# A change to a kernel

A Trainium2 kernel in Tile. Each change is traced through the code before it is run; then its result is given, and at the end why.

## The inputs

From the reference program:

~~~python
D_MODEL = 1024
BATCH = 1
SEQ = 256
DEPTH = 2
CHUNK = 64
Q_BLOCK = 128
ROPE_THETA = 10000.0
EPS = 1e-6
A_HEADS = 4
A_HEAD_DIM = 64
A_WIDTH = A_HEADS * 2 * A_HEAD_DIM
B_HEADS = 8
B_HEAD_DIM = 64
B_WIDTH = B_HEADS * B_HEAD_DIM
IDX_HEADS = 4
IDX_DIM = 64
TOPK_MAX = 256
C_HEADS = 8
C_HEAD_DIM = 64
C_WIDTH = C_HEADS * C_HEAD_DIM
C_LEFT_CHUNKS = 8
REL_CLIP = 256
N_EXPERTS = 16
N_GROUPS = 4
EXPERTS_PER_GROUP = N_EXPERTS // N_GROUPS
TOP_K = 2
D_FF_EXPERT = 512
N_BRANCHES = 3
IN_SIZES = (
    A_WIDTH, A_WIDTH, A_WIDTH,
    B_WIDTH, B_HEAD_DIM, B_HEAD_DIM,
    IDX_HEADS * IDX_DIM, IDX_DIM, IDX_HEADS,
    C_WIDTH, C_WIDTH, C_WIDTH,
    N_BRANCHES * D_MODEL,
)
IN_COLS = sum(IN_SIZES)
kernel_name = "hybrid_gated_diff_dsa_chunkband_grouped_moe"
~~~

The reference program's inputs, by name, type and shape:

~~~text
x: float32 [1, 256, 1024]
c: float32 [1, 1024]
positions: int32 [1, 256]
norm1_g: float32 [2, 1024]
norm2_g: float32 [2, 1024]
w_mod: float32 [2, 1024, 6144]
b_mod: float32 [2, 6144]
w_in: float32 [2, 1024, 7108]
lambda_q1: float32 [2, 64]
lambda_k1: float32 [2, 64]
lambda_q2: float32 [2, 64]
lambda_k2: float32 [2, 64]
a_norm_g: float32 [2, 128]
c_rel_bias: float32 [2, 8, 513]
w_branch_a: float32 [2, 512, 1024]
w_branch_b: float32 [2, 512, 1024]
w_branch_c: float32 [2, 512, 1024]
w_out: float32 [2, 1024, 1024]
router_w: float32 [1024, 16]
router_b: float32 [16]
exp_w1: float32 [2, 16, 1024, 512]
exp_w3: float32 [2, 16, 1024, 512]
exp_w2: float32 [2, 16, 512, 1024]
final_g: float32 [1024]
~~~

## The kernel

This version passes the check below. Parts that the changes do not touch are left out, as marked.

~~~python
import math
from contextlib import ExitStack
import numpy as np
import concourse.bass as bass
import concourse.tile as tile
from concourse import mybir
from concourse.masks import make_identity
F32 = mybir.dt.float32
F32R = mybir.dt.float32r
BF16 = mybir.dt.bfloat16
I32 = mybir.dt.int32
AF = mybir.ActivationFunctionType
# ... lines 13 to 16 left out
L = 2
D = 1024
T = 256
KT = D // 128
# ... lines 21 to 43 left out
HEAVY = list(range(3, 8))
HEAVY_W = [-(-(2 * T // (i + 1)) // 8) * 8 for i in HEAVY]
HEAVY_OFF = [sum(HEAVY_W[:j]) for j in range(len(HEAVY))]
HEAVY_GROUPS = [[0, 1], [2, 3, 4]]
LIGHT_OFF = sum(HEAVY_W)
# ... lines 49 to 61 stand in the diff
        self.nc = tc.nc
# ... lines 63 to 69 stand in the diff
        self.n_names = 0
    def nm(self, s):
        self.n_names += 1
        return f"{s}{self.n_names}"
    def psum(self, tag):
        return self.ps.tile([128, 512], F32, tag=tag, name=self.nm(tag), bufs={"mm": 3, "t": 2, "y": 3}[tag])
    def t(self, pool, shape, dt, tag, bufs=1):
        return pool.tile(shape, dt, tag=tag, name=self.nm(tag), bufs=bufs)
    def add(self, key, src, n=512, block=None, split=True):
        u = Unit(key, src, n, block)
        self.stream.append(u)
# ... lines 81 to 93 stand in the diff
        for u in self.stream:
            if u.key == key:
                assert u.tile is not None, key
# ... lines 97 to 103 stand in the diff
        if i >= len(self.preps):
            return False
        u = self.preps[i]
        if u.tile is None:
            return False
        nc = self.nc
        if u.halves is None:
            u.halves = []
        src = u.tile[:, 2 * h:2 * h + 2, :u.n]
        hi = self.t(self.ring, [128, 2, 512], F32R, "hi", HALF_BUFS)
        lo = self.t(self.ring, [128, 2, 512], F32R, "lo", HALF_BUFS)
        nc.scalar.copy(hi[:, :, :u.n], src)
        nc.vector.tensor_sub(lo[:, :, :u.n], src, hi[:, :, :u.n].bitcast(F32))
        u.halves.append((hi, lo))
        self.prep_at += 1
        if h == 1:
            self.release(u)
        return True
    def split_to(self, u, h, ahead=2):
        want = 2 * self.preps.index(u) + h
        while self.prep_at <= want:
            assert self.prep_one(), u.key
        while self.prep_at <= want + ahead:
            if not self.prep_one():
                break
        return u.halves[h]
    def prologue(self):
        nc, g, a = self.nc, self.g, self.a
        t = self.t
        self.sm = t(g, [128, SM_W], F32, "sm")
        nc.sync.dma_start(self.sm, a["smalls"])
        S = {k: self.sm[:, o:e] for k, (o, e) in SM.items()}
# ... lines 136 to 148 stand in the diff
            nc.vector.memset(self.ones, 1.0)
            self.ones_bf = t(g, [128, 128], BF16, "onesbf")
            nc.vector.memset(self.ones_bf, 1.0)
            self.tri = t(g, [128, 128], BF16, "tri")
            nc.vector.memset(self.tri, 1.0)
            nc.gpsimd.affine_select(self.tri, self.tri, pattern=[[1, 128]], compare_op=ALU.is_gt,
                                    fill=0.0, base=0, channel_multiplier=-1)
            self.slot = t(g, [128, 128], F32, "slot")
            nc.gpsimd.iota(self.slot, pattern=[[1, 128]], base=-1024, channel_multiplier=0,
# ... lines 158 to 169 left out
            nc.vector.tensor_add(self.sel, self.ident[:, 0:16], self.ident[:, 32:48])
            nc.vector.tensor_add(self.sel, self.sel, self.ident[:, 64:80])
            nc.vector.tensor_add(self.sel, self.sel, self.ident[:, 96:112])
            cs = t(pro, [128, 8], F32, "cs")
            nc.scalar.activation(cs, S["c"], AF.Silu)
# ... lines 175 to 213 left out
        self.mod = [t(g, [128, 6, 8], F32, f"mod{l}") for l in range(L)]
        self.scale = [[t(g, [128, 8], F32, f"sc{l}{j}") for j in range(2)] for l in range(L)]
    def mod_matmul(self, l, c):
        nc = self.nc
        acc = self.psum("mm")
        for h in range(2):
            u = self.raw(("mod", l, c, h))
            for q in range(4):
                nc.tensor.matmul(acc[32 * q:32 * q + 32], self.cact[:, 4 * h + q, :], u.tile[:, q, :],
                                 start=(h == 0), stop=(h == 1), tile_position=(0, 32 * q), skip_group_check=True)
            self.release(u)
        sb = self.t(self.g, [128, 512], F32, "modsb", 1)
        nc.scalar.copy(sb, acc)
        return sb
    def mod_finish(self, l, c, sb):
        nc = self.nc
        tp = self.psum("t")
        for b in range(4):
            nc.tensor.transpose(tp[:, 128 * b:128 * b + 128], sb[:, 128 * b:128 * b + 128], self.ident)
        j, k0 = divmod(4 * c, 8)
        out = self.mod[l][:, j, k0:k0 + 4]
        nc.vector.tensor_reduce(out, tp.rearrange("p (b q r) -> p b q r", b=4, q=4)[:, :, :, 0], axis=AX.X, op=ALU.add)
        o = SM["bmod"][0] + 48 * l + 4 * c
        nc.vector.tensor_add(out, out, self.sm[:, o:o + 4])
        if j in (1, 4):
            o = SM["n1" if j == 1 else "n2"][0] + 8 * l + k0
            nc.vector.scalar_tensor_tensor(self.scale[l][j // 4][:, k0:k0 + 4], out, 1.0, self.sm[:, o:o + 4],
                                           op0=ALU.add, op1=ALU.mult)
    def mod_chunk(self, l, c):
        self.mod_finish(l, c, self.mod_matmul(l, c))
    def sum_squares(self, acc, k):
        nc = self.nc
        sq = self.t(self.g, [128, T], F32, "uv", 2)
        nc.scalar.activation(sq, self.xT[:, k], AF.Square)
        nc.tensor.matmul(acc[:, :T], self.ones, sq, start=(k == 0), stop=(k == KT - 1))
    def rstd(self, acc):
        nc = self.nc
        std = self.t(self.g, [128, T], F32, "std")
        nc.scalar.activation(std, acc[:, :T], AF.Sqrt, bias=self.eps, scale=1.0 / D)
        nc.vector.reciprocal(std, std)
# ... lines 254 to 261 stand in the diff
            sh = shift[:, k:k + 1]
            if keep is None:
                nc.scalar.activation(self.uh[:, k], v, AF.Identity, bias=sh)
                nc.vector.scalar_tensor_tensor(self.ul[:, k], v, sh, self.uh[:, k].bitcast(F32),
# ... lines 266 to 271 stand in the diff
            u = self.raw((*key, h))
            for q in range(2):
                hi, lo = self.split_to(u, q)
                for tt in range(2):
                    o = outs[tt][:, :u.n]
                    for k in range(2):
                        kk = 4 * h + 2 * q + k
                        uh = self.uh[:, kk, 128 * tt:128 * tt + 128]
                        ul = self.ul[:, kk, 128 * tt:128 * tt + 128]
                        nc.tensor.matmul(o, uh, hi[:, k, :u.n], start=(kk == 0), stop=False)
                        nc.tensor.matmul(o, uh, lo[:, k, :u.n], start=False, stop=False)
                        nc.tensor.matmul(o, ul, hi[:, k, :u.n], start=False, stop=(kk == 7))
            yield
    def by_channel(self, key, outs, mh, ml):
        nc = self.nc
        for h in range(2):
            u = self.raw((*key, h))
            for q in range(2):
                hi, lo = self.split_to(u, q)
                for b in range(4):
                    o = outs[b // 2][:, T * (b % 2):T * (b % 2) + T]
                    cs = slice(128 * b, 128 * b + 128)
# ... lines 294 to 315 left out
    def to_channels(self, r, dst, tt):
        nc = self.nc
        tp = self.psum("t")
# ... lines 319 to 323 left out
        for tt in range(2):
# ... lines 325 to 333 left out
        for tt in range(2):
# ... lines 335 to 343 left out
    def scores(self, qt, q, blocks, k, kblock):
# ... lines 345 to 347 left out
        for j, b in enumerate(blocks):
            for r in range(2):
                rows = slice(64 * r, 64 * r + 64)
# ... lines 351 to 373 left out
    def top(self, qt, rounds):
# ... lines 375 to 377 left out
        for _ in range(rounds):
# ... lines 379 to 385 left out
    def softmax(self, br, qt, blocks, s):
# ... lines 387 to 393 left out
        for r in range(2):
            sv = s[r].rearrange("p (j k) -> p j k", j=nj)
            pv = p[:, r].rearrange("p (j k) -> p j k", j=nj)
            if br == "A":
# ... lines 398 to 400 left out
                src, scale = sv, 0.125
            else:
# ... lines 403 to 409 left out
                src, scale = pv, 1.0
# ... lines 411 to 425 left out
    def turn(self, br, p):
        nc = self.nc
        pT = self.t(self.w, [128, 2, 512], F32, "pT")
        for r in range(1 if br == "A" else 2):
            tp = self.psum("t")
# ... lines 431 to 434 left out
    def values(self, br, qt, blocks, pT):
# ... lines 436 to 440 left out
        for j, b in enumerate(blocks):
            js = slice(128 * j, 128 * j + 128)
# ... lines 443 to 474 left out
    def turn_a(self):
# ... lines 476 to 478 left out
        for qt in range(2):
            tp = self.psum("t")
            for b in range(4):
                nc.tensor.transpose(tp[:, 128 * b:128 * b + 128], self.oA[qt][:, 128 * b:128 * b + 128], self.ident)
            tv = tp.rearrange("p (b q) -> p b q", b=4)
# ... lines 484 to 487 left out
    def branch(self, br, c, first, last):
# ... lines 489 to 491 left out
        halves = [self.split_to(u, 0, 3), self.split_to(u, 1)]
# ... lines 493 to 511 left out
    def mixers(self, l):
# ... lines 513 to 517 left out
        after = {}
# ... lines 519 to 522 left out
        held = {}
# ... lines 524 to 527 left out
        def post(c):
            outs = held[c]
# ... lines 530 to 570 left out
        def job(name, br, qt, blocks, s0):
# ... lines 572 to 577 left out
            at(s0 + 3, lambda: self.values(br, qt, blocks, state.pop(name)))
# ... lines 579 to 586 left out
        at(12, lambda: setattr(self, "oA", [t(w, [128, 512], F32, "rope", 2) for _ in range(2)]))
# ... lines 588 to 594 left out
        mods = self.mod_plan[l]
        step = 0
        for i, c in enumerate(order):
            held[c] = [self.psum("mm") for _ in range(2)]
            gen = (self.by_token if c in ("bi", "bq", "aq", "ak", "av", "cv") else
                   lambda key, outs: self.by_channel(key, outs, self.uh, self.ul))(("in", l, c), held[c])
            for _ in gen:
                last = step == step_of[c] + 1
                if last:
# ... lines 604 to 611 stand in the diff
        def drain():
            for s in sorted(done):
                for fn in after[s]:
                    fn()
        if done:
# ... lines 617 to 619 left out
        self.acc = "B"
# ... lines 621 to 624 left out
        for c in ("gC0", "gC1"):
            outs = [self.psum("mm") for _ in range(2)]
            for _ in self.by_channel(("in", l, c), outs, self.uh, self.ul):
                pass
            if c == "gC0":
                self.sg["C"] = t(w, [128, KT, T], F32, "sg", 2)
            for d in range(2):
                k = 4 * int(c[2]) + 2 * d
                nc.scalar.activation(self.sg["C"][:, k:k + 2], outs[d].rearrange("p (e t) -> p e t", e=2), AF.Sigmoid)
        self.mh = t(self.g, [128, KT, T], F32R, "uh")
        self.ml = t(self.g, [128, KT, T], F32R, "ul")
        self.branch("C", 0, False, True)
        self.branch("C", 1, False, True)
        acc = self.psum("y")
        for oc in range(2):
            outs = [self.psum("mm") for _ in range(2)]
            for _ in self.by_channel(("out", l, oc), outs, self.mh, self.ml):
                pass
            for b in range(4):
                k = 4 * oc + b
                nc.vector.scalar_tensor_tensor(self.xT[:, k], outs[b // 2][:, T * (b % 2):T * (b % 2) + T],
# ... lines 646 to 652 stand in the diff
        rw = S["rw"].rearrange("p (k e) -> p k e", k=KT)
        lt = self.psum("mm")
        for k in range(KT):
            q = k % 4
            nc.tensor.matmul(lt[32 * q:32 * q + 32, :T], rw[:, k], rows[:, k], start=(k < 4), stop=(k >= 4),
                             tile_position=(0, 32 * q), skip_group_check=True)
        lts = t(e, [128, T], F32, "lts")
        nc.scalar.copy(lts, lt[:, :T])
# ... lines 661 to 666 stand in the diff
        nc.vector.tensor_add(sel, aff, S["rb"].unsqueeze(1).to_broadcast([128, 2, 16]))
        s4 = sel.rearrange("p a (g i) -> p (a g) i", i=4)
# ... lines 669 to 672 left out
        grp = t(e, [128, 8], F32, "grp")
        nc.vector.tensor_reduce(grp, pair, axis=AX.X, op=ALU.max)
        gv = grp.rearrange("p (a g) -> p a g", a=2)
# ... lines 676 to 679 left out
        nc.vector.tensor_tensor(rank, rank, self.down16[:, 0:4].unsqueeze(1).to_broadcast([128, 2, 4]), op=ALU.mult)
        nc.vector.tensor_reduce(best, rank, axis=AX.X, op=ALU.max)
        nc.vector.tensor_tensor(rank, rank, best.unsqueeze(2).to_broadcast([128, 2, 4]), op=ALU.not_equal)
        nc.vector.tensor_scalar(rank, rank, NEG, None, op0=ALU.mult)
        nc.vector.tensor_tensor(s4, s4, rank.rearrange("p a g -> p (a g)").unsqueeze(2).to_broadcast([128, 8, 4]),
                                op=ALU.add)
        m8 = t(e, [128, 2, 8], F32, "em8")
        mask = t(e, [128, 2, 16], F32, "mask")
        for tt in range(2):
            nc.vector.max(m8[:, tt], sel[:, tt])
        nc.vector.memset(m8[:, :, 2:8], -NEG)
# ... lines 691 to 696 stand in the diff
        for tt in range(2):
            nc.tensor.matmul(cnt[:, :16], self.ones_bf, maskb[:, tt], start=(tt == 0), stop=(tt == 1))
        key = t(e, [128, 16], F32, "key")
        nc.vector.scalar_tensor_tensor(key, cnt[:, :16], 32.0, self.down16, op0=ALU.mult, op1=ALU.add)
        big = t(e, [128, 16, 16], F32, "big")
        nc.vector.tensor_tensor(big, key.unsqueeze(1).to_broadcast([128, 16, 16]),
                                key.unsqueeze(2).to_broadcast([128, 16, 16]), op=ALU.is_gt)
        place = t(e, [128, 16], F32, "place")
        nc.vector.tensor_reduce(place, big, axis=AX.X, op=ALU.add)
        at = t(e, [128, 16, 16], F32, "at")
        nc.vector.tensor_tensor(at, place.unsqueeze(1).to_broadcast([128, 16, 16]),
                                self.up16.unsqueeze(2).to_broadcast([128, 16, 16]), op=ALU.is_equal)
        nc.vector.tensor_tensor(big, at, self.up16.unsqueeze(1).to_broadcast([128, 16, 16]), op=ALU.mult)
        who = t(e, [128, 16], F32, "who")
        nc.vector.tensor_reduce(who, big, axis=AX.X, op=ALU.add)
        self.who = t(e, [128, 16], I32, "whoi")
        nc.vector.tensor_copy(self.who, who)
# ... lines 714 to 719 stand in the diff
        nc.vector.tensor_reduce(wsum, comb, axis=AX.X, op=ALU.add)
        nc.vector.reciprocal(wsum, wsum)
        nc.vector.tensor_tensor(comb, comb, wsum.unsqueeze(2).to_broadcast([128, 2, 16]), op=ALU.mult)
        self.combp = t(e, [128, 2, 16], F32, "combp")
        maskp = t(e, [128, 2, 16], F32, "maskp")
        for src, dst in ((mask, maskp), (comb, self.combp)):
            for tt in range(2):
                nc.vector.tensor_tensor(big, at, src[:, tt].unsqueeze(1).to_broadcast([128, 16, 16]), op=ALU.mult)
                nc.vector.tensor_reduce(dst[:, tt], big, axis=AX.X, op=ALU.add)
        nc.vector.tensor_copy(maskb, maskp)
        rk = self.psum("mm")
# ... lines 731 to 734 left out
        nc.vector.scalar_tensor_tensor(rank2, maskp, -1024.0, rk[:, :32].rearrange("p (a e) -> p a e", a=2),
                                       op0=ALU.mult, op1=ALU.add)
        self.comb2 = t(e, [128, 2, 32], F32R, "comb2")
        nc.scalar.copy(self.comb2[:, :, 0:16], self.combp)
        nc.vector.tensor_sub(self.comb2[:, :, 16:32], self.combp, self.comb2[:, :, 0:16].bitcast(F32))
        self.oh = t(e, [128, 2, SLOTS], F32R, "oh")
        for tt in range(2):
            nc.vector.tensor_tensor(self.oh[:, tt, LIGHT_OFF:].rearrange("p (i s) -> p i s", s=64),
                                    self.slot[:, 0:64].unsqueeze(1).to_broadcast([128, NE - LIGHT0, 64]),
                                    rank2[:, tt, LIGHT0:].unsqueeze(2).to_broadcast([128, NE - LIGHT0, 64]),
                                    op=ALU.is_equal)
            for j, i in enumerate(HEAVY):
# ... lines 747 to 752 stand in the diff
        return self.regs[i]
    def to_tokens(self, rows):
        nc = self.nc
        self.th = self.t(self.e, [128, 2, D], F32R, "th")
        self.tl = self.t(self.e, [128, 2, D], F32R, "tl")
        for tt in range(2):
            for c in range(2):
                tp = self.psum("t")
                for b in range(4):
                    nc.tensor.transpose(tp[:, 128 * b:128 * b + 128], rows[:, 4 * c + b, 128 * tt:128 * tt + 128],
                                        self.ident)
                cs = slice(512 * c, 512 * c + 512)
                nc.scalar.copy(self.th[:, tt, cs], tp)
                nc.vector.tensor_sub(self.tl[:, tt, cs], tp, self.th[:, tt, cs].bitcast(F32))
    def gather_heavy(self, grp):
        nc = self.nc
        js = HEAVY_GROUPS[grp]
        o = HEAVY_OFF[js[0]]
        w = sum(HEAVY_W[j] for j in js)
        gh = self.t(self.e, [128, KT, 232], F32R, "gh")
        gl = self.t(self.e, [128, KT, 232], F32R, "gl")
        for k in range(0, KT, 2):
            for part, (src, dst) in enumerate(((self.th, gh), (self.tl, gl))):
                ps = self.psum("y")
# ... lines 777 to 783 left out
    def gather_light(self, grp):
        nc = self.nc
        o = LIGHT_OFF + 256 * grp
        self.gb = self.t(self.e, [128, KT, T], F32, "rows")
        for k in range(0, KT, 2):
            ps = self.psum("y")
            for b in range(2):
                n = 0
                for src in (self.th, self.tl):
                    for tt in range(2):
                        nc.tensor.matmul(ps[:, T * b:T * b + T], src[:, tt, 128 * (k + b):128 * (k + b) + 128],
                                         self.oh[:, tt, o:o + T], start=(n == 0), stop=(n == 3))
                        n += 1
            (nc.scalar.copy if k % 4 == 0 else nc.vector.tensor_copy)(self.gb[:, k:k + 2],
                                                                       ps.rearrange("p (b s) -> p b s", b=2))
    def back(self, o, w):
        nc = self.nc
        tp = self.psum("t")
        for tt in range(2):
            nc.tensor.transpose(tp[0:w, 128 * tt:128 * tt + 128], self.oh[:, tt, o:o + w].bitcast(F32), self.ident)
        for tt in range(2):
            nc.tensor.matmul(tp[0:w, T:T + 32], self.oh[:, tt, o:o + w], self.comb2[:, tt], start=(tt == 0),
                             stop=(tt == 1), skip_group_check=True)
        st = self.t(self.e, [128, T], F32R, "st", 3)
        nc.vector.tensor_copy(st[0:w], tp[0:w, 0:T])
        cw2 = self.t(self.e, [128, 32], F32, "cw2", 3)
        nc.vector.tensor_copy(cw2[0:w], tp[0:w, T:T + 32])
# ... lines 811 to 835 stand in the diff
                    hi, lo = self.split_to(u, q)
                    for tt in range(2):
                        for k in range(2):
                            kk = 4 * h + 2 * q + k
                            uh = self.uh[:, kk, 128 * tt:128 * tt + 128]
                            ul = self.ul[:, kk, 128 * tt:128 * tt + 128]
# ... lines 842 to 870 stand in the diff
                    oo = o[:, T * e:T * e + T]
                    cs = slice(128 * (2 * d + e), 128 * (2 * d + e) + 128)
                    for b in range(4):
                        hi, lo = halves[b // 2]
                        nc.tensor.matmul(oo, hi[:, b % 2, cs], gh[:, b], start=(b == 0), stop=False)
                        nc.tensor.matmul(oo, hi[:, b % 2, cs], gl[:, b], start=False, stop=False)
                        nc.tensor.matmul(oo, lo[:, b % 2, cs], gh[:, b], start=False, stop=(b == 3))
                self.residual(l, 4 * c + 2 * d, o)
            yield
    def heavy_in(self, l, j):
        nc = self.nc
# ... lines 882 to 889 stand in the diff
                u = self.raw(("ex", l, i, wn, h))
                for q in range(2):
                    hi, lo = self.split_to(u, q)
                    for k in range(2):
                        kk = 4 * h + 2 * q + k
# ... lines 895 to 903 stand in the diff
            o = self.psum("y")
            for e in range(2):
                cs = slice(512 * c + 128 * (2 * d + e), 512 * c + 128 * (2 * d + e) + 128)
                nc.tensor.matmul(o[:, T * e:T * e + T], yh[0:w, cs], st[0:w], start=True, stop=False)
                nc.tensor.matmul(o[:, T * e:T * e + T], yl[0:w, cs], st[0:w], start=False, stop=True)
            self.residual(l, 4 * c + 2 * d, o)
    def keep_y(self, o, c, w, yh, yl):
        cs = slice(512 * c, 512 * c + 512)
        self.nc.scalar.copy(yh[0:w, cs], o[0:w])
        self.nc.vector.tensor_sub(yl[0:w, cs], o[0:w], yh[0:w, cs].bitcast(F32))
# ... lines 914 to 920 stand in the diff
        yield
        yh = self.t(self.e, [128, D], F32R, "yeh")
# ... lines 923 to 929 stand in the diff
                    f = 2 * q + b
                    nc.tensor.matmul(o[0:w], gh[:, f, 0:w], hi[:, b], start=(f == 0), stop=False)
                    nc.tensor.matmul(o[0:w], gh[:, f, 0:w], lo[:, b], start=False, stop=False)
                    nc.tensor.matmul(o[0:w], gl[:, f, 0:w], hi[:, b], start=False, stop=(f == 3))
            self.keep_y(o, c, w, yh, yl)
            yield
        for c in range(2):
            self.scatter(l, c, w, st, yh, yl)
            yield
    def light_in(self, l, p):
# ... lines 940 to 947 stand in the diff
                us = [self.raw(("ex", l, i + x, wn, h)) for x in range(2)]
                for k in range(4):
                    kk = 4 * h + k
                    for x in range(2):
                        nc.tensor.matmul(o[64 * x:64 * x + 64], self.gb[:, kk, s0 + 64 * x:s0 + 64 * x + 64],
# ... lines 953 to 966 stand in the diff
        yh = self.t(self.e, [128, D], F32R, "yeh")
# ... lines 968 to 974 stand in the diff
                                     start=(b == 0), stop=(b == 3), skip_group_check=True)
            for u in us:
                self.release(u)
            self.keep_y(o, c, 128, yh, yl)
            yield
        for c in range(2):
            self.scatter(l, c, 128, st, yh, yl)
# ... lines 982 to 1008 stand in the diff
            return lambda: w[r0:r0 + 512, c0:c0 + n].rearrange("(k p) n -> p k n", p=128)
        def mod(l, c):
            for h in range(2):
                self.add(("mod", l, c, h), block(a["w_mod"][l], 512 * h, 512 * c), split=False)
        def proj(l, c):
            c0, n = COLS[c]
            for h in range(2):
                self.add(("in", l, c, h), block(a["w_in"][l], 512 * h, c0, n), n)
        self.mod_plan = [{3: 4, 5: 5, 7: 6, 9: 7, 11: 8, 13: 9, 15: 10, 17: 11}, {3: 6, 5: 7, 7: 8, 9: 9}]
        order = ["bi", "bq", "aq", "ak", "av", "gB0", "cq", "ck", "cv", "gB1", "gA0", "gA1"]
        for l in range(L):
            if l == 0:
                for c in range(4):
                    mod(0, c)
            for i, c in enumerate(order):
                c0, n = COLS[c]
                for h in range(2):
                    self.add(("in", l, c, h), block(a["w_in"][l], 512 * h, c0, n), n)
                    s = 2 * i + h
                    if s in self.mod_plan[l]:
                        mod(l, self.mod_plan[l][s])
            for br in ("b", "a"):
                for c in range(2):
                    self.add(("br", l, br.upper(), c), block(a["w_branch_" + br][l], 0, 512 * c))
            proj(l, "gC0")
            proj(l, "gC1")
            for c in range(2):
                self.add(("br", l, "C", c), block(a["w_branch_c"][l], 0, 512 * c))
            for oc in range(2):
                for h in range(2):
                    self.add(("out", l, oc, h), block(a["w_out"][l], 512 * h, 512 * oc))
            for c in (range(0, 6) if l == 0 else range(10, 12)):
                mod(1, c)
            def expert(i, wn, h, split, l=l):
                def src():
                    r = self.reg(i)
                    if wn == "w2":
                        v = a["exp_w2"][l][bass.ds(r, 1), :, 512 * h:512 * h + 512]
                    else:
# ... lines 1048 to 1060 stand in the diff
        self.prologue()
# ... lines 1062 to 1096 stand in the diff
    f = {k: np.asarray(v) for k, v in inputs.items()}
    def cols(v):
        return v.reshape(-1, 128).T
    inv = (10000.0 ** (-np.arange(32) / 32)).astype(np.float32)
    rw = np.zeros((128, KT, 32), np.float32)
    rw[:, :, :NE] = f["router_w"].reshape(KT, 128, NE).transpose(1, 0, 2)
# ... lines 1103 to 1132 left out
~~~

## The check

Each version is built for the chip and then run in the instruction-level simulator with its race detector on. The run must end, and the outputs must be finite and agree with the reference within bounds. A version can fail by a data race, a semaphore race, a deadlock, NaN or inf, wrong values, a read of memory that it has not written, or a refusal by the build. The simulator fills memory that was never written with NaN and refuses most reads of bytes that still belong to an earlier tile. Tile gives a tile its slot at its first write; tiles of one tag take their slots in the order in which the code first writes them, while other ready work may be reordered; a deadlock over slots is found when the kernel is built.

## Change 1, to the kernel above

~~~diff
--- before.py
+++ after.py
@@ -49,13 +49,28 @@
 LIGHT0 = 8
 SLOTS = LIGHT_OFF + 64 * (NE - LIGHT0)
 SEQ = ["D0", "L0", "D1", "L1", "D2", "H0", "H1", "L2", "H2", "H3", "H4", "L3"]
-RAW_BUFS = 5
-HALF_BUFS = 5
+RAW_BUFS = 6
+RAW_EXTRA = 1
+HALF_BUFS = 4
+def expert_steps():
+    steps, prev = [], None
+    for name in SEQ + [None]:
+        outs = []
+        if prev is not None:
+            outs = [("out", prev, x) for x in range(3 if prev[0] == "D" else 5)]
+        if name is not None:
+            for x in range(4):
+                steps.append(("in", name, x))
+                steps += outs[x:x + 1] if x < 3 else outs[3:]
+        else:
+            steps += outs
+        prev = name
+    return steps
 class Unit:
-    __slots__ = ("src", "n", "key", "tile", "read", "halves", "block")
+    __slots__ = ("src", "n", "key", "tile", "slot", "halves", "block")
     def __init__(self, key, src, n=512, block=None):
         self.key, self.src, self.n, self.block = key, src, n, block
-        self.tile, self.read, self.halves = None, False, None
+        self.tile, self.slot, self.halves = None, None, None
 class Kernel:
     def __init__(self, ctx, tc, a):
         self.ctx, self.tc, self.a = ctx, tc, a
@@ -63,7 +78,9 @@
         self.g = ctx.enter_context(tc.tile_pool(name="g", bufs=1))
         self.ring = ctx.enter_context(tc.tile_pool(name="ring", bufs=1))
         self.ps = ctx.enter_context(tc.tile_pool(name="ps", bufs=1, space=PSUM))
-        self.stream, self.issued, self.done = [], 0, 0
+        self.stream, self.issued = [], 0
+        self.slots = [f"raw{i}" for i in range(RAW_BUFS)]
+        self.e = None
         self.preps = []
         self.prep_at = 0
         self.ready = set()
@@ -81,13 +98,16 @@
         if split:
             self.preps.append(u)
     def pump(self):
-        while self.done < len(self.stream) and self.stream[self.done].read:
-            self.done += 1
-        while self.issued < len(self.stream) and self.issued < self.done + RAW_BUFS:
+        while self.issued < len(self.stream):
             u = self.stream[self.issued]
             if u.block is not None and u.block not in self.ready:
                 return
-            u.tile = self.t(self.ring, [128, 4, 512], F32, "raw", RAW_BUFS)
+            fits = [x for x in self.slots if x[0] == "r" or u.block is not None]
+            if not fits:
+                return
+            u.slot = fits[0]
+            self.slots.remove(u.slot)
+            u.tile = self.t(self.ring if u.slot[0] == "r" else self.e, [128, 4, 512], F32, u.slot)
             self.nc.sync.dma_start(u.tile[:, :, :u.n], u.src())
             self.issued += 1
     def raw(self, key):
@@ -97,7 +117,8 @@
                 return u
         raise KeyError(key)
     def release(self, u):
-        u.read = True
+        if u.slot[0] == "r" or self.e is not None:
+            self.slots.append(u.slot)
         self.pump()
     def prep_one(self):
         i, h = divmod(self.prep_at, 2)
@@ -136,13 +157,13 @@
         self.S = S
         posi = t(g, [128, 2], I32, "posi")
         nc.sync.dma_start(posi, a["positions"])
+        self.xT = t(g, [128, KT, T], F32, "xT")
+        nc.sync.dma_start(self.xT, a["x"].rearrange("(k p) t -> p k t", p=128))
         self.pump()
-        self.xT = t(g, [128, KT, T], F32, "xT")
         tmp = self.tc.tile_pool(name="pro", bufs=1)
         with tmp as pro:
             lamq = t(pro, [128, 2, 256], F32, "lamq")
             nc.sync.dma_start(lamq, a["lams"].rearrange("p (a b) -> p a b", a=2))
-            nc.sync.dma_start(self.xT, a["x"].rearrange("(k p) t -> p k t", p=128))
             self.ident = t(g, [128, 128], F32, "ident")
             make_identity(nc, self.ident)
             self.ones = t(g, [128, 128], F32, "ones")
@@ -254,8 +275,9 @@
         return std
     def modulate(self, rstd, scale, shift, keep=None):
         nc = self.nc
-        self.uh = self.t(self.g, [128, KT, T], F32R, "uh")
-        self.ul = self.t(self.g, [128, KT, T], F32R, "ul")
+        if keep is None:
+            self.uh = self.t(self.g, [128, KT, T], F32R, "uh")
+            self.ul = self.t(self.g, [128, KT, T], F32R, "ul")
         for k in range(KT):
             v = self.t(self.g, [128, T], F32, "uv", 2)
             nc.vector.scalar_tensor_tensor(v, self.xT[:, k], scale[:, k:k + 1], rstd, op0=ALU.mult, op1=ALU.mult)
@@ -266,6 +288,8 @@
                                                op0=ALU.add, op1=ALU.subtract)
             else:
                 nc.scalar.activation(keep[:, k], v, AF.Identity, bias=sh)
+            if k % 2:
+                yield
     def by_token(self, key, outs):
         nc = self.nc
         for h in range(2):
@@ -604,8 +628,10 @@
                     post(c)
                 for fn in after.get(step, ()):
                     fn()
+                if step - 1 in mods:
+                    self.mod_finish(l, mods[step - 1], held.pop("mod"))
                 if step in mods:
-                    self.mod_chunk(l, mods[step])
+                    held["mod"] = self.mod_matmul(l, mods[step])
                 step += 1
         n = step
         done = [s for s in after if s >= n]
@@ -646,7 +672,7 @@
                                                self.mod[l][:, 2, k:k + 1], self.xT[:, k], op0=ALU.mult, op1=ALU.add)
                 self.sum_squares(acc, k)
         return acc
-    def route(self, l, rows):
+    def route(self, l, rows, fill):
         nc, e = self.nc, self.e
         t = self.t
         S = self.S
@@ -661,6 +687,12 @@
         lg = self.psum("mm")
         for tt in range(2):
             nc.tensor.matmul(lg[:, 16 * tt:16 * tt + 16], lts[:, 128 * tt:128 * tt + 128], self.sel, start=True, stop=True)
+        late = []
+        def more(n=1):
+            for _ in range(n):
+                if fill:
+                    lc = fill.pop(0)
+                    late.append((lc, self.mod_matmul(*lc)))
         aff = t(e, [128, 2, 16], F32, "aff")
         nc.scalar.activation(aff, lg[:, :32].rearrange("p (a e) -> p a e", a=2), AF.Sigmoid)
         sel = t(e, [128, 2, 16], F32, "rsel")
@@ -691,6 +723,7 @@
         for tt in range(2):
             nc.vector.match_replace(sel[:, tt], m8[:, tt], sel[:, tt], PICKED)
         nc.vector.tensor_scalar(mask, sel, 0.5 * (NEG + PICKED), None, op0=ALU.is_lt)
+        more()
         maskb = t(e, [128, 2, 16], BF16, "maskb")
         nc.vector.tensor_copy(maskb, mask)
         cnt = self.psum("mm")
@@ -714,6 +747,10 @@
         self.regs = {}
         self.ready.add(l)
         self.pump()
+        self.to_tokens(rows)
+        for lc, sb in late:
+            self.mod_finish(*lc, sb)
+        late = []
         comb = t(e, [128, 2, 16], F32, "comb")
         wsum = t(e, [128, 2], F32, "wsum")
         nc.vector.tensor_mul(comb, aff, mask)
@@ -747,6 +784,13 @@
                 o, wd = HEAVY_OFF[j], HEAVY_W[j]
                 nc.vector.tensor_scalar(self.oh[:, tt, o:o + wd], self.slot[:, :wd], rank2[:, tt, i:i + 1], None,
                                         op0=ALU.is_equal)
+        while fill:
+            more()
+            lc, sb = late.pop(0)
+            self.mod_finish(*lc, sb)
+        for k in range(KT):
+            nc.scalar.copy(self.uh[:, k], rows[:, k])
+            nc.vector.tensor_sub(self.ul[:, k], rows[:, k], self.uh[:, k].bitcast(F32))
     def reg(self, i):
         if i not in self.regs:
             self.regs[i] = self.nc.values_load(self.who[0:1, i:i + 1], engines=(SP,), min_val=0, max_val=NE - 1)
@@ -811,25 +855,34 @@
         cw = self.t(self.e, [128, 16], F32, "cw", 3)
         nc.vector.tensor_add(cw[0:w], cw2[0:w, 0:16], cw2[0:w, 16:32])
         return st, cw
-    def gated(self, p1, p3, weights):
-        nc = self.nc
-        top = max(r.stop for r, _ in weights)
+    def silu(self, p1, w):
         sil = self.t(self.e, [128, FF], F32, "sil", 2)
+        self.nc.scalar.activation(sil[0:w], p1[0:w], AF.Silu)
+        return sil
+    def gated(self, sil, p3, weights):
         g = self.t(self.e, [128, FF], F32, "gg", 2)
-        nc.scalar.activation(sil[0:top], p1[0:top], AF.Silu)
         for r, col in weights:
-            nc.vector.scalar_tensor_tensor(g[r], sil[r], col, p3[r], op0=ALU.mult, op1=ALU.mult)
+            self.nc.vector.scalar_tensor_tensor(g[r], sil[r], col, p3[r], op0=ALU.mult, op1=ALU.mult)
         return g
     def residual(self, l, k, ps):
         nc = self.nc
         for b in range(2):
             nc.vector.scalar_tensor_tensor(self.xT[:, k + b], ps[:, T * b:T * b + T], self.mod[l][:, 5, k + b:k + b + 1],
                                            self.xT[:, k + b], op0=ALU.mult, op1=ALU.add)
+    def turn_g(self, g, w, dst_h, dst_l, off):
+        nc = self.nc
+        tp = self.psum("t")
+        for b in range(4):
+            nc.tensor.transpose(tp[:, w * b:w * b + w], g[0:w, 128 * b:128 * b + 128], self.ident[0:w, 0:w])
+        tv = tp[:, :4 * w].rearrange("p (b s) -> p b s", b=4)
+        nc.scalar.copy(dst_h[:, :, off:off + w], tv)
+        if dst_l is not None:
+            nc.vector.tensor_sub(dst_l[:, :, off:off + w], tv, dst_h[:, :, off:off + w].bitcast(F32))
     def dense_in(self, l, i):
         nc = self.nc
-        outs = []
+        sils = []
         for wn in ("w1", "w3"):
-            o = [self.psum("mm"), self.psum("mm")] if wn == "w1" else [self.psum("mm"), self.psum("y")]
+            o = [self.psum("mm"), self.psum("mm")]
             for h in range(2):
                 u = self.raw(("ex", l, i, wn, h))
                 for q in range(2):
@@ -842,29 +895,24 @@
                             nc.tensor.matmul(o[tt], uh, hi[:, k], start=(kk == 0), stop=False)
                             nc.tensor.matmul(o[tt], uh, lo[:, k], start=False, stop=False)
                             nc.tensor.matmul(o[tt], ul, hi[:, k], start=False, stop=(kk == 7))
+                if h == 1:
+                    if wn == "w1":
+                        sils = [self.silu(o[tt], 128) for tt in range(2)]
+                    else:
+                        self.g_out = [self.gated(sils[tt], o[tt], [(slice(0, 128), self.combp[:, tt, i:i + 1])])
+                                      for tt in range(2)]
                 yield
-            outs.append(o)
-        self.g_tiles = [self.gated(outs[0][tt], outs[1][tt], [(slice(0, 128), self.combp[:, tt, i:i + 1])])
-                        for tt in range(2)]
-    def turn_g(self, g, w, dst_h, dst_l, off):
-        nc = self.nc
-        tp = self.psum("t")
-        for b in range(4):
-            nc.tensor.transpose(tp[:, w * b:w * b + w], g[0:w, 128 * b:128 * b + 128], self.ident[0:w, 0:w])
-        tv = tp[:, :4 * w].rearrange("p (b s) -> p b s", b=4)
-        nc.scalar.copy(dst_h[:, :, off:off + w], tv)
-        if dst_l is not None:
-            nc.vector.tensor_sub(dst_l[:, :, off:off + w], tv, dst_h[:, :, off:off + w].bitcast(F32))
     def dense_out(self, l, i):
         nc = self.nc
+        gs = self.g_out
         gh = self.t(self.e, [128, 4, T], F32R, "gth")
         gl = self.t(self.e, [128, 4, T], F32R, "gtl")
         for tt in range(2):
-            self.turn_g(self.g_tiles[tt], 128, gh, gl, 128 * tt)
+            self.turn_g(gs[tt], 128, gh, gl, 128 * tt)
         yield
         for c in range(2):
             u = self.raw(("ex", l, i, "w2", c))
-            halves = [self.split_to(u, 0, 3), self.split_to(u, 1)]
+            halves = [self.split_to(u, 0, 2), self.split_to(u, 1)]
             for d in range(2):
                 o = self.psum("y")
                 for e in range(2):
@@ -882,8 +930,8 @@
         i, w = HEAVY[j], HEAVY_W[j]
         gh, gl, base = self.gx
         s = slice(HEAVY_OFF[j] - base, HEAVY_OFF[j] - base + w)
-        self.hback = self.back(HEAVY_OFF[j], w)
-        outs = []
+        st, cw = self.back(HEAVY_OFF[j], w)
+        sil = None
         for wn in ("w1", "w3"):
             o = self.psum("mm")
             for h in range(2):
@@ -895,9 +943,12 @@
                         nc.tensor.matmul(o[0:w], gh[:, kk, s], hi[:, k], start=(kk == 0), stop=False)
                         nc.tensor.matmul(o[0:w], gh[:, kk, s], lo[:, k], start=False, stop=False)
                         nc.tensor.matmul(o[0:w], gl[:, kk, s], hi[:, k], start=False, stop=(kk == 7))
+                if h == 1:
+                    if wn == "w1":
+                        sil = self.silu(o, w)
+                    else:
+                        self.g_out = (self.gated(sil, o, [(slice(0, w), cw[0:w, i:i + 1])]), st)
                 yield
-            outs.append(o)
-        self.hg = self.gated(outs[0], outs[1], [(slice(0, w), self.hback[1][0:w, i:i + 1])])
     def scatter(self, l, c, w, st, yh, yl):
         nc = self.nc
         for d in range(2):
@@ -914,7 +965,7 @@
     def heavy_out(self, l, j):
         nc = self.nc
         i, w = HEAVY[j], HEAVY_W[j]
-        g, st = self.hg, self.hback[0]
+        g, st = self.g_out
         gh = self.t(self.e, [128, 4, T], F32R, "gth")
         gl = self.t(self.e, [128, 4, T], F32R, "gtl")
         self.turn_g(g, w, gh, gl, 0)
@@ -923,7 +974,7 @@
         yl = self.t(self.e, [128, D], F32R, "yel")
         for c in range(2):
             u = self.raw(("ex", l, i, "w2", c))
-            o = self.psum("mm")
+            o = self.psum("y")
             for q in range(2):
                 hi, lo = self.split_to(u, q)
                 for b in range(2):
@@ -940,8 +991,8 @@
         nc = self.nc
         i = LIGHT0 + 2 * p
         s0 = 128 * (p % 2)
-        self.lback = self.back(LIGHT_OFF + 128 * p, 128)
-        outs = []
+        st, cw = self.back(LIGHT_OFF + 128 * p, 128)
+        sil = None
         for wn in ("w1", "w3"):
             o = self.psum("mm")
             for h in range(2):
@@ -953,14 +1004,17 @@
                                          us[x].tile[:, k], start=(kk == 0), stop=(kk == 7), skip_group_check=True)
                 for u in us:
                     self.release(u)
+                if h == 1:
+                    if wn == "w1":
+                        sil = self.silu(o, 128)
+                    else:
+                        self.g_out = (self.gated(sil, o, [(slice(0, 64), cw[0:64, i:i + 1]),
+                                                          (slice(64, 128), cw[64:128, i + 1:i + 2])]), st)
                 yield
-            outs.append(o)
-        cw = self.lback[1]
-        self.lg = self.gated(outs[0], outs[1], [(slice(0, 64), cw[0:64, i:i + 1]), (slice(64, 128), cw[64:128, i + 1:i + 2])])
     def light_out(self, l, p):
         nc = self.nc
         i = LIGHT0 + 2 * p
-        g, st = self.lg, self.lback[0]
+        g, st = self.g_out
         gt = self.t(self.e, [128, 4, 128], F32, "gt")
         self.turn_g(g, 128, gt, None, 0)
         yield
@@ -968,7 +1022,7 @@
         yl = self.t(self.e, [128, D], F32R, "yel")
         for c in range(2):
             us = [self.raw(("ex", l, i + x, "w2", c)) for x in range(2)]
-            o = self.psum("mm")
+            o = self.psum("y")
             for b in range(4):
                 for x in range(2):
                     nc.tensor.matmul(o[64 * x:64 * x + 64], gt[:, b, 64 * x:64 * x + 64], us[x].tile[:, b],
@@ -982,27 +1036,23 @@
             yield
     def experts(self, l):
         gathered = set()
-        def need(kind, grp):
-            if (kind, grp) not in gathered:
-                gathered.add((kind, grp))
-                (self.gather_heavy if kind == "H" else self.gather_light)(grp)
-        prev = None
-        def run(gen):
-            if gen is not None:
-                for _ in gen:
-                    pass
-        for name in SEQ:
+        gens = {}
+        ins = {"D": self.dense_in, "H": self.heavy_in, "L": self.light_in}
+        outs = {"D": self.dense_out, "H": self.heavy_out, "L": self.light_out}
+        for what, name, x in expert_steps():
             kind, n = name[0], int(name[1:])
-            if kind == "H":
-                need("H", next(x for x, js in enumerate(HEAVY_GROUPS) if n in js))
-                inn, out = self.heavy_in(l, n), lambda n=n: self.heavy_out(l, n)
-            elif kind == "L":
-                need("L", n // 2)
-                inn, out = self.light_in(l, n), lambda n=n: self.light_out(l, n)
-            else:
-                inn, out = self.dense_in(l, n), lambda n=n: self.dense_out(l, n)
-            run(inn)
-            run(out())
+            if what == "in" and x == 0:
+                grp = None
+                if kind == "H":
+                    grp = next(y for y, js in enumerate(HEAVY_GROUPS) if n in js)
+                elif kind == "L":
+                    grp = n // 2
+                if grp is not None and (kind, grp) not in gathered:
+                    gathered.add((kind, grp))
+                    (self.gather_heavy if kind == "H" else self.gather_light)(grp)
+            if x == 0:
+                gens[what, name] = (ins if what == "in" else outs)[kind](l, n)
+            next(gens[what, name], None)
     def plan(self):
         a = self.a
         def block(w, r0, c0, n=512):
@@ -1048,13 +1098,17 @@
                         v = a["exp_" + wn][l][bass.ds(r, 1), 512 * h:512 * h + 512, :]
                     return v.rearrange("o (k p) n -> p (o k) n", p=128)
                 self.add(("ex", l, i, wn, h), src, block=l, split=split)
-            for name in SEQ:
+            for what, name, x in expert_steps():
                 kind, n = name[0], int(name[1:])
                 ids = {"D": [n], "H": [HEAVY[n % len(HEAVY)]], "L": [LIGHT0 + 2 * n, LIGHT0 + 2 * n + 1]}[kind]
-                for wn in ("w1", "w3", "w2"):
-                    for h in range(2):
-                        for i in ids:
-                            expert(i, wn, h, kind != "L")
+                for i in ids:
+                    if what == "in":
+                        expert(i, ("w1", "w3")[x // 2], x % 2, kind != "L")
+                    elif x in (1, 2):
+                        expert(i, "w2", x - 1, kind != "L")
+    def warm(self, n):
+        for _ in range(n):
+            self.prep_one()
     def build(self):
         nc, tc = self.nc, self.tc
         self.plan()
@@ -1062,35 +1116,34 @@
         acc = self.psum("y")
         for k in range(KT):
             self.sum_squares(acc, k)
+        rstd = self.rstd(acc)
         for c in range(4):
             self.mod_chunk(0, c)
         for l in range(L):
             m = self.mod[l]
-            self.modulate(self.rstd(acc), self.scale[l][0], m[:, 0])
+            for _ in self.modulate(rstd, self.scale[l][0], m[:, 0]):
+                self.warm(1)
             with tc.tile_pool(name=f"w{l}", bufs=1) as self.w:
                 acc = self.mixers(l)
             with tc.tile_pool(name=f"e{l}", bufs=1) as self.e:
+                self.slots += [f"x{i}" for i in range(RAW_EXTRA)]
                 rows = self.t(self.e, [128, KT, T], F32, "rows")
-                self.modulate(self.rstd(acc), self.scale[l][1], m[:, 3], rows)
-                fill = [(1, c) for c in (range(0, 6) if l == 0 else range(10, 12))]
-                for lc in fill[:2]:
-                    self.mod_chunk(*lc)
-                self.route(l, rows)
-                for lc in fill[2:]:
-                    self.mod_chunk(*lc)
-                for k in range(KT):
-                    nc.scalar.copy(self.uh[:, k], rows[:, k])
-                    nc.vector.tensor_sub(self.ul[:, k], rows[:, k], self.uh[:, k].bitcast(F32))
-                self.to_tokens(rows)
+                for _ in self.modulate(self.rstd(acc), self.scale[l][1], m[:, 3], rows):
+                    pass
+                self.route(l, rows, [(1, c) for c in (range(0, 6) if l == 0 else range(10, 12))])
                 self.experts(l)
+                self.slots = [x for x in self.slots if x[0] == "r"]
+            self.e = None
             acc = self.psum("y")
             for k in range(KT):
                 self.sum_squares(acc, k)
-        rstd = self.rstd(acc)
+            rstd = self.rstd(acc)
         fg = self.S["fg"]
+        out = self.a["out"].rearrange("(k p) t -> p k t", p=128)
         for k in range(KT):
             nc.vector.scalar_tensor_tensor(self.xT[:, k], self.xT[:, k], fg[:, k:k + 1], rstd, op0=ALU.mult, op1=ALU.mult)
-        nc.sync.dma_start(self.a["out"].rearrange("(k p) t -> p k t", p=128), self.xT)
+            if k % 4 == 3:
+                nc.sync.dma_start(out[:, k - 3:k + 1], self.xT[:, k - 3:k + 1])
 def kernel(**inputs):
     import concourse.bacc as bacc
     from concourse.bass_utils import run_bass_kernel_spmd
~~~

### Trace

1. Hunks in order.
- Constants: `RAW_BUFS` 5 to 6 with `RAW_EXTRA = 1`, `HALF_BUFS` 5 to 4; new `expert_steps()`; `Unit.slot` replaces `Unit.read`.
- `pump`/`release`: one tag per raw slot, `raw0`..`raw5` in `ring` and `x0` in `self.e`, kept in a free list.
- Prologue: the `xT` load comes before `pump`.
- `modulate`: allocates `uh`/`ul` only if `keep is None`; becomes a generator.
- `mixers`: mod matmul and finish are split over two steps through `held["mod"]`.
- `route`: takes `fill`, calls `to_tokens` and the `uh`/`ul` copies itself.
- `silu`/`gated`: split; PSUM tags of several outputs go from `mm` to `y`; `g_out` passes results on.
- `experts`/`plan`: both follow `expert_steps()`.
- `build`: `warm`, a moved `rstd`, `self.e = None`, the output in two DMAs.

2. Raw slots. Does any unit get a slot that it may not use? A unit with `block` None gets only names starting with `r`, by `if x[0] == "r" or u.block is not None`; `0 is not None` holds, so layer 0's experts may use `x0`. The names are dropped by `self.slots = [x for x in self.slots if x[0] == "r"]` before `self.e = None`. `x0` holds only expert units of the current layer, all consumed inside `experts`. This closes.

3. `expert_steps` by hand. First trip, D0: `in D0 0..3` with no outs. Second, L0: in 0, out D0 0, in 1, out D0 1, in 2, out D0 2, in 3, and `outs[3:]` is empty. With a previous H or L the last trip adds outs 3 and 4. The final `None` trip emits L3's five outs. `dense_in` yields four times, `dense_out` 1 + 2 = 3, `heavy_out` 1 + 2 + 2 = 5. The counts agree. The stream adds w2 half `x - 1` for x in (1, 2), which is when the out generators ask for c = 0 and 1.

4. `g_out`. Is it overwritten before it is read? It is set at `in` x = 3 of the previous expert. The out generator reads it on its first `next`, after the next expert's `in` x = 0, and that expert writes it only at x = 3. Local `st`, `cw` and `sil` hold the rest. Closed.

5. Half ring at 4. `split_to(u, 0, 2)` prepares want..want+2; `split_to(u, 1)` reaches want+3: four live halves, four slots. The branch call with `ahead` 3 prepares want..want+3, again four. For layer 0 `warm(1)` runs four times, preparing both halves of `bi` 0 and 1: four live. For layer 1 up to two may already be prepared from H4's lookahead, so six may be asked for. The fifth write then waits for the matmuls of the first `bi` half; those need only `uh`, `ul` and the first half, none of which needs the fifth. So this makes no cycle by itself.

6. PSUM tags. Dense w1 holds two `mm`, read by `silu` before w3 takes two more; three slots suffice as the silu reads free the first pair. Heavy and light outs use one `y` and `scatter` others, with three slots. No cycle shows.

7. `uh` ownership. The `modulate` hunk:
`if keep is None:` / `self.uh = self.t(self.g, [128, KT, T], F32R, "uh")`.
Question: which tile does `self.uh` name in `route` and `dense_in`? Follow layer 0.
- `self.modulate(rstd, self.scale[l][0], m[:, 0])`, `keep` None: tile U1 of tag `uh`, and U1l of tag `ul`, are allocated and written.
- `mixers` reads them, the last printed time in `self.by_channel(("in", l, c), outs, self.uh, self.ul)` for `gC0`, `gC1`.
- Then `self.mh = t(self.g, [128, KT, T], F32R, "uh")` and `self.ml = ... "ul"`: tile M1 of the same tag. `t` has `bufs=1` by default, so U1 and M1 share one slot. `self.uh` still names U1.
- M1 is used by `self.by_channel(("out", l, oc), outs, self.mh, self.ml)`, whose result goes into `self.xT`.
- `self.modulate(self.rstd(acc), self.scale[l][1], m[:, 3], rows)`: `keep` is `rows`, so no tile is allocated now. Before the change a third tile, U2, was made here.
- `route` ends with `nc.scalar.copy(self.uh[:, k], rows[:, k])` and `nc.vector.tensor_sub(self.ul[:, k], ...)`, and `dense_in` reads `self.uh[:, kk, ...]`. With no new allocation these are accesses to U1 and U1l.

8. Could something printed rebind the name? The visible parts of `mixers`, `route`, `to_tokens` and `build` assign `self.mh`, `self.ml`, `self.th`, `self.tl`, but not `self.uh`. Some lines of `mixers` and `route` are left out; none shown rebinds it, and the verdict rests on the printed ones.

9. Consequence. U1 is released only after all its accessors, which now include the copies in `route` and the matmuls of D0, D1 and D2. M1's first write, in branch C of layer 0, needs that one slot, so it waits for U1's release. The copies in `route` read `rows`, written from `self.xT`; `self.xT` is updated from the `out` matmuls, which read M1. So M1's write waits on U1's release, that on the copy, the copy on `rows`, `rows` on `xT`, and `xT` on M1. The cycle is closed, and no reordering breaks it because every edge is data or slot. Tag `ul` repeats it.

10. Could it instead appear as a read of another tile's bytes? That would need U1's slot to be handed over with accesses still outstanding. The release depends on every accessor, so M1 never gets the slot, and the cycle over slots is found when the kernel is built.

11. Remaining places. `held.pop("mod")`: the mod plan's steps are odd and two apart, the finish falls one step later, at even steps; the last, 17, finishes at 18 of 24. `late` in `route`: one fill matmul via `more()`, finished after `to_tokens`, then `while fill` goes one at a time, matching `modsb` with one buffer. The final output DMAs cover k = 0..3 and 4..7, after the writes. For DMA ordering the Trainium skill's DMA page says that completion semaphores, not the queue, order dependent transfers; Tile emits those.

12. Weighing. The stream, slots, generators and `g_out` hold. The one fault, certain on every schedule and met in layer 0 at the build, is the stale `self.uh`/`self.ul` whose single slot is claimed by `self.mh`/`self.ml`. The forecast is a slot deadlock.

Verdict before the run: it deadlocks (chance of passing: 4 in 100).

### Result

The version deadlocked.

~~~text
DeadlockException: Deadlock detected!
Tile uh491_2829 (needed by I-2868, InstTensorCopy from kernel.py::534) is waiting for a slot of tag 'uh' of pool 'g' (bufs=1); all of that tag's slots are held by uh71_279.
Tile raw2504_2907 (needed by I-2908, InstDMACopy from kernel.py::111) is waiting for a slot of tag 'raw2' of pool 'ring' (bufs=1); all of that tag's slots are held by raw2463_2532.
If the tiles on a line above must be live at the same time, raise bufs= for their tag or give some of them another tag.
  line 1180, in kernel: with tile.TileContext(nc) as tc, ExitStack() as ctx:
~~~

## Trying a fix

Steps 7 and 9 found this fault: uh71_279 is U1, and uh491_2829 is M1, whose I-2868 cannot get the one slot of tag 'uh'. The raw2 line, raw2504_2907 behind raw2463_2532, is likely the stalled stream. New names just before the copies in route cure it.

~~~diff
--- before.py
+++ after.py
@@ -789,4 +789,6 @@
             lc, sb = late.pop(0)
             self.mod_finish(*lc, sb)
+        self.uh = self.t(self.g, [128, KT, T], F32R, "uh")
+        self.ul = self.t(self.g, [128, KT, T], F32R, "ul")
         for k in range(KT):
             nc.scalar.copy(self.uh[:, k], rows[:, k])
~~~

U1 now ends at gC1 and M1 at the out matmuls, so each slot passes forward: U1, M1, U2, then the next layer. The two allocations reuse existing tags and add no space. The risk left is a second fault behind the deadlock: six halves asked of four slots when warm runs in layer 1. It has no dependency cycle, so a pass is likely. Chance of passing: 88 in 100.

The patched version passed the check.

The pass confirms that the two allocations before the copies in `route` cure the fault for the check; the patched version was not run on a chip. They give up nothing of the change, since `modulate` still allocates only for `keep is None`. Allocating on every call in `modulate` would be another place, at the price of that guard. The new `ul` line was not tested alone, and calling the `raw2` line the stalled stream stays a guess.

## Why change 1 failed

The deciding rule: Tile frees a slot only after every accessor of its tile, those later in the code included, and `t` gives these tags one slot by its default `bufs=1`. The release is Tile's own rule; the slot rules under the check add that a tile takes its slot at its first write, and the message confirms the single slot. Before the change, `modulate` allocated a fresh `uh` and `ul` on every call, so the same copies, which then stood in `build`, never reached back past `self.mh` and `self.ml`.

On a chip. The build stops while the instructions are being ordered, so no program exists and nothing reaches a chip.

The trace in hindsight. Step 7 decided it by following the name `self.uh` past U1, M1 and the U2 that is no longer made, and step 9 closed the cycle; both hold. Step 8 left open whether left-out lines of `mixers` and `route` rebind the name; the message settles that for `self.uh`, since the first tile is still the holder. Step 9's "Tag `ul` repeats it" is not named by the message, though the code supports it and the patched version allocates `ul` anew as well. Step 5's six prepared halves against `HALF_BUFS = 4`, and the tags of step 6, are untouched by the patched version, so the check finds no deadlock in them.

To carry over. When a change makes an allocation conditional or moves it, follow the attribute to every later write and read: if another tile of the same single-slot tag is first written in between, and the later access depends on that tile, the slot can never be freed.
